# A change to a kernel

A Trainium2 kernel in raw Bass. Each change is traced through the code before it is run; then its result is given, and at the end why.

## The inputs

From the reference program:

~~~python
D_MODEL = 1024
BATCH = 1
SEQ = 256
DEPTH = 2
GRID_W = 64
CTX_LEN = 256
N_MIXERS = 2
HEAD_DIM = 64
NORM_EPS = 1e-6
ATTN_SCALE = HEAD_DIM ** -0.5
A_HEADS = 16
A_KV_HEADS = 4
A_GROUP = A_HEADS // A_KV_HEADS
A_WIDTH = A_HEADS * HEAD_DIM
A_KV_WIDTH = A_KV_HEADS * HEAD_DIM
A_IN = 2 * A_WIDTH + 2 * A_KV_WIDTH
ROPE_THETA = 10000.0
ROPE_AXIS_DIM = HEAD_DIM // 2
ROPE_HALF = ROPE_AXIS_DIM // 2
Q_BLOCK = 128
B_HEADS = 16
B_WIDTH = B_HEADS * HEAD_DIM
B_IN = 4 * B_WIDTH
WIN_R = 8
WIN_C = 16
N_A_LAYERS = (DEPTH + N_MIXERS - 1) // N_MIXERS
N_B_LAYERS = DEPTH // N_MIXERS
N_HEADS = 16
HEAD_DIM_2 = D_MODEL // N_HEADS
MOBA_BLOCK = 256
MOBA_TOPK = 3
N_BUCKETS = 32
MAX_DISTANCE = 128
D_FF = 2816
N_EXPERTS = 8
TOP_K = 2
D_FF_EXPERT = 3584
N_DENSE = (DEPTH + 1) // 2
N_MOE = DEPTH // 2
RMS_EPS = 1e-6
NEG_BIG = -1e30
_drawn_inputs = setup_inputs
def setup_inputs(seed=0):
    out = dict(first_inputs(seed))
    for name, value in second_inputs(seed + 1).items():
        if name != "x":
            out[name + "_2"] = value
    return out
def setup_inputs(seed=0):
    import zlib
    import numpy as np
    out = dict(_drawn_inputs(seed))
    spreads = {}
    factors = {'norm_g': 8.0,
     'a_q_norm_g': 4.456,
     'a_k_norm_g': 8.0,
     'b_rpb': 34.095,
     'final_norm_2': 7.937}
    for name, (base, spread) in spreads.items():
        noise = np.random.default_rng([zlib.crc32(name.encode()), seed]).standard_normal(out[name].shape)
        drawn = base * np.exp(spread * noise) if base else spread * noise
        out[name] = __import__('jax').numpy.asarray(drawn.astype(out[name].dtype))
    for name, factor in factors.items():
        out[name] = (out[name] * factor).astype(out[name].dtype)
    return out
~~~

## The kernel

This version passes the check below. Parts that the changes do not touch are left out, as marked.

~~~python
from contextlib import ExitStack
import numpy as np
import concourse.bass as bass
from concourse import mybir
ALU = mybir.AluOpType
ACT = mybir.ActivationFunctionType
AX = mybir.AxisListType
F32 = mybir.dt.float32
F32R = mybir.dt.float32r
I32 = mybir.dt.int32
U32 = mybir.dt.uint32
P = 128
D = 1024
CH = D // P
TOK = 256
TT = TOK // P
HEADS, HD = 16, 64
PAIRS = HEADS // 2
KVH = 4
GRID_W = 64
GROWS = TOK // GRID_W
# ... lines 22 to 24 left out
EXP, FE = 8, 3584
UW = 2048
NRAW, NSPLIT = 3, 3
NEG = -1e30
# ... lines 29 to 34 stand in the diff
NVEC = 112
def shape_constants():
    f = np.float32
    tok = np.arange(TOK)
    inv = f(10000.0) ** (-np.arange(0, 32, 2, dtype=f) / f(32))
    ang = np.stack([(tok // GRID_W).astype(f)[:, None] * inv, (tok % GRID_W).astype(f)[:, None] * inv], 1)
# ... lines 41 to 44 left out
    col = GRID_W - 1 - np.arange(P) % GRID_W
    c0 = np.clip(col - 8, 0, GRID_W - 16)[:, None]
    kc = np.arange(GRID_W)[None, :]
    near = np.where((kc >= c0) & (kc < c0 + 16), 0.0, NEG)
    strict = (k < q).astype(f)
    causal = np.concatenate([np.where(k <= P - 1 - q, 0.0, NEG),
# ... lines 51 to 60 left out
K_ID, K_NEAR, K_STRICT, K_NEGS, K_CAUSAL, K_END = 0, 128, 192, 320, 448, 832
def build(nc, A, out, dbg=None, stop=None):
# ... lines 63 to 68 left out
    units, at, unit_at = [], {}, {}
# ... lines 70 to 136 left out
    last_unit = {k: unit_at[k, len(v) - 1, 1] for k, v in blocks_of.items()}
# ... lines 138 to 141 left out
    with top:
        semaphores = {}
        def sem(name):
            if name not in semaphores:
                semaphores[name] = top.enter_context(nc.semaphore(name))
            return semaphores[name]
        def sb(name, shape, dt=F32, ctx=top):
            return ctx.enter_context(nc.sbuf_tensor(name, shape, dt))
        bank = [top.enter_context(nc.psum_tensor(f"bank{i}", [P, 512], F32)) for i in range(8)]
# ... lines 151 to 155 left out
        near, strict = ident[:, K_NEAR:K_STRICT], ident[:, K_STRICT:K_NEGS]
        negstrict, causal = ident[:, K_NEGS:K_CAUSAL], ident[:, K_CAUSAL:K_END]
        eye = ident[:, 0:P]
        vec_t = sb("vec_t", [P, NVEC])
        ones = sb("ones", [P, TOK])
        stat = sb("stat", [P, 16])
        qk_root = sb("qk_root", [P, 8])
        minus_half = sb("minus_half", [P, 8])
        diag = sb("diag", [P, 2 * TT, P])
        gate_b = sb("gate_b", [P, 2, D])
        route = sb("route", [P, 2 * P])
# ... lines 167 to 172 stand in the diff
        prob_t = sb("prob_t", [P, 2, 512], F32, ahead)
        work = sb("work", [P, 4, 512], F32, ahead)
        mod = sb("mod", [P, 2, 2 * CH, 2], F32, ahead)
        gain = sb("gain", [P, 2, CH, 2], F32, ahead)
        silu_c = sb("silu_c", [P, CH, 2], F32, ahead)
        negmax = sb("negmax", [P, 4, 4], F32, ahead)
        total = sb("total", [P, 4, 4], F32, ahead)
        inv = sb("inv", [P, 4, 4], F32, ahead)
        lay_a = ExitStack()
        ahead.enter_context(lay_a)
        q_a = sb("q_a", [P, PAIRS, 2 * TOK], F32, lay_a)
        k_a = sb("k_a", [P, KVH, 2 * TOK], F32, lay_a)
        v_a = sb("v_a", [P, 2 * TT, KVH * HD], F32, lay_a)
        z_a = sb("z_a", [P, CH, 2 * TOK], F32, lay_a)
# ... lines 187 to 190 left out
        c_parts = sb("c_parts", [P, CH, 4], F32R, lay_a)
        lay_a.close()
        lay_b = ExitStack()
        q_b = sb("q_b", [P, PAIRS, TOK], F32, lay_b)
# ... lines 195 to 207 stand in the diff
        hid_lo = sb("hid_lo", [P, 2, 512], F32R, lay_2)
        lay_2.close()
        ahead.close()
# ... lines 211 to 213 left out
        xe_hi = sb("xe_hi", [P, CH, P], F32R)
        xe_lo = sb("xe_lo", [P, CH, P], F32R)
# ... lines 216 to 252 left out
        def wait_used(eng, m):
            name, n = used_by[m]
            eng.wait_ge(sem(name), n)
# ... lines 256 to 264 left out
        def attention_plan():
            plans = {}
            ua = []
            for p in range(PAIRS):
# ... lines 269 to 271 left out
            for p in range(PAIRS):
                for par in range(2):
                    ua.append((2 * p + par, [(t, TOK + t * P, TOK, TOK, t * TOK) for t in range(TT)], PAIRS + p))
            plans["a"] = ua
            plans["b"] = [u for u in ua if u[2] < PAIRS]
            plans["s"] = [(h, [(0, 0, 0, P, 0), (1, P, 0, TOK, P)], h // 2) for h in range(HEADS)]
# ... lines 278 to 284 stand in the diff
        def key_operand(st, h, k0, n):
            par = h % 2 * HD
            if st == "a":
                return k_a[par:par + HD, h // 4, k0:k0 + n]
            return (k_b if st == "b" else k_2)[par:par + HD, h // 2, k0:k0 + n]
# ... lines 290 to 297 left out
        for role in ("transposed", "h_full", "h_hi", "h_lo"):
            signals[role] = {st: CH for st in whole}
        for role in ("negmax", "exp"):
            signals[role] = {st: len(plans[st]) for st in "abm"}
        for role in ("scores", "prob", "prob_turned", "prob_t", "mixed"):
            signals[role] = {st: len(plans[st]) for st in "absm"}
        for role in ("gated", "out_hi", "out_lo"):
            signals[role] = {st: plans[st][-1][2] + 1 for st in "absm"}
        stage_sem = {role: sem(role) for role in signals}
        def reached(st, role, n):
# ... lines 308 to 313 stand in the diff
            return bank[7 if l else 2 + cb % 2]
        def mod_row_of(cb):
            return mod_row[:] if cb < 4 else gate_row[:, (cb - 4) * 512:(cb - 3) * 512]
# ... lines 317 to 325 left out
        def _(sp):
            def load_unit(n):
                ap, a = units[n]
# ... lines 329 to 364 stand in the diff
                sp.dma_start(out[0].rearrange("(t p) d -> p t d", p=P), xs[:, 0:TT, :]).then_inc(sem("stored"), 16)
                sp.wait_ge(sem("stored"), 16)
                return
            def load_expert_unit(v, n, kind, j, half, e):
                if kind == 2:
                    src = A["e_w2_2"][0, e, j * 512:(j + 1) * 512, half * 512:(half + 1) * 512]
                else:
                    src = A["e_w1_2" if kind == 1 else "e_w3_2"][0, e, half * 512:(half + 1) * 512, j * 512:(j + 1) * 512]
                src = src.rearrange("a (c p) n -> p (a c) n", p=P) if len(src.shape) == 3 else src.rearrange("(c p) n -> p c n", p=P)
                sp.wait_ge(x_raw_free, v * NV + n + 1)
                sp.dma_start(ring6(raw, raw_x, n, 4), src).then_inc(x_landed[n % 6], 16)
# ... lines 376 to 384 left out
            sp.wait_ge(sem("routed"), 1)
# ... lines 386 to 393 left out
            sp.wait_ge(sem("y_done"), TT)
            sp.dma_start(out[0].rearrange("(t p) d -> p t d", p=P), xs[:, TT:2 * TT, :]).then_inc(sem("stored"), 16)
            sp.wait_ge(sem("stored"), 16)
        @block.scalar
        def _(act):
            state = {"split": 0}
            def load(dst, src, name, n=16):
                act.dma_start(dst, src).then_inc(sem(name), n)
# ... lines 402 to 430 left out
            nc.scalar.activation(prob[0:HEADS, 0, 0:T5W], bank[7][0:HEADS, 0:T5W], ACT.Copy).then_inc(sem("t5_copied"), 1)
            act.wait_ge(sem("t5_copied"), 1)
            act.dma_start(scratch, prob[0:HEADS, 0, 0:T5W]).then_inc(sem("t5_rows_stored"), 16)
# ... lines 434 to 439 left out
            def keep_mod_row(l, cb):
                wait_used(act, unit_at[f"mod{l}", cb, 1])
# ... lines 442 to 449 left out
            def norm(st, tiles, x_done, read_before):
                act.wait_ge(*x_done)
                act.wait_ge(sem("t5_rows_stored"), 16)
                for t in range(tiles):
                    if t:
                        act.wait_ge(*reached(st, "squares", t))
                    nc.scalar.activation(prob[:, 0:2, :].rearrange("p a n -> p (a n)"), xs[:, t, :], ACT.Square,
                                         accum_out=stat[:, t:t + 1]).then_inc(stage_sem["squares"], 1)
                if read_before is not None:
                    wait_used(act, read_before)
                for c in range(CH):
                    act.wait_ge(*reached(st, "h_full", c + 1))
                    nc.scalar.activation(h_hi[:, c, 0:tiles * P], work[:, c % 2, 0:tiles * P], ACT.Copy).then_inc(stage_sem["h_hi"], 1)
            def linear(name, blocks, per_block, evac, after=None):
                g0 = group_at[name]
                for cb in range(blocks):
                    split(unit_at[name, cb, 1] + 3)
# ... lines 467 to 469 left out
                        evac(cb, i, bank[g % 4]).then_inc(emptied["act"], 1)
                    if after:
                        after(cb)
            def attention(st):
# ... lines 474 to 495 stand in the diff
                                last = nc.scalar.activation(prob[:, i % 3, c0:c0 + nk], s[:, c0:c0 + nk], ACT.Exp,
# ... lines 497 to 506 stand in the diff
                        act.wait_ge(*reached(st, "prob_turned", u + 1))
                        if u >= 2:
                            act.wait_ge(*reached(st, "mixed", u - 1))
                        nc.scalar.activation(prob_t[:, u % 2, 0:w], bank[T_BANK[u % 2]][:, 0:w], ACT.Copy)\
                          .then_inc(stage_sem["prob_t"], 1)
                    u = i - lag - 2
                    if u in ends:
                        p = ends[u]
                        act.wait_ge(*reached(st, "gated", p + 1))
                        nc.scalar.activation(out_hi(p, h_hi), gated_slot(p), ACT.Copy).then_inc(stage_sem["out_hi"], 1)
            norm("n0", 4, (sem("x_landed"), 32), None)
            def evac_a(cb, i, b):
                if cb < 3:
# ... lines 520 to 522 left out
                    if cb < 2:
                        return nc.scalar.activation(prob[:, j % 3, :], b[:], ACT.Copy)
                    nc.scalar.activation(v_a[:, i, :], b[:, 256:512], ACT.Copy)
                    return nc.scalar.activation(prob[:, j % 3, 0:256], b[:, 0:256], ACT.Copy)
                return nc.scalar.activation(z_a[:, (cb - 3) * 4 + i, :], b[:], ACT.Silu)
            def turn_a(cb):
# ... lines 529 to 532 left out
                if 1 <= cb <= 3:
                    for tt in range(4):
                        j = 4 * (cb - 1) + tt
                        act.wait_ge(sem("a_qk_turned"), j + 1)
                        src = bank[4 + j % 3][:].rearrange("p (c t) -> p c t", c=4)
# ... lines 538 to 545 left out
            def out_hi(p, ring):
# ... lines 547 to 553 left out
            norm("n1", 4, (sem("a_x_done"), 8), last_unit["a_out"])
# ... lines 555 to 573 left out
            for t in range(TT):
                if t:
                    act.wait_ge(*reached("f1", "squares", t))
                nc.scalar.activation(prob[:, 0:2, :].rearrange("p a n -> p (a n)"), xs[:, t, :], ACT.Square,
                                     accum_out=stat[:, t:t + 1]).then_inc(stage_sem["squares"], 1)
            def evac_qkv(flip):
                def evac(cb, i, b):
                    c = cb % 2 * 4 + i
                    if cb < 2:
                        src = flipped(b) if flip else b[:, 0:TOK].rearrange("p (t n) -> p t n", t=TT)
# ... lines 584 to 589 left out
            norm("n2", 2, (sem("f1_x_done"), 2), last_unit["b_out"])
# ... lines 591 to 684 left out
        def _(dve):
            state = {"split": 0}
            last_count = {}
            def then(ins, name):
                last_count[name] = last_count.get(name, 0) + 1
                ins.then_inc(sem(name), 1)
                dve.wait_ge(sem(name), last_count[name])
# ... lines 692 to 719 left out
            def add_mod_bias(l, cb):
                dve.wait_ge(sem("mod_turned"), 4 * l + cb + 1)
                b = vec_t[:, V_BMOD + 24 * l + 4 * cb:V_BMOD + 24 * l + 4 * cb + 4]
                nc.vector.tensor_tensor(mod[:, l, 4 * cb:4 * cb + 4, :], mod_bank(l, cb)[:, 0:8].rearrange("p (c w) -> p c w", w=2),
                                        b.unsqueeze(2).broadcast_to([P, 4, 2]), ALU.add).then_inc(sem("mod_ready"), 1)
# ... lines 725 to 736 left out
            def roots(st, tiles):
                dve.wait_ge(*reached(st, "squares", tiles))
                v, r = stat[:, 4:4 + tiles], stat[:, 8:8 + tiles]
                nc.vector.tensor_scalar(v, stat[:, 0:tiles], 1.0 / D, EPS, ALU.mult, ALU.add).then_inc(stage_sem["mean"], 1)
                dve.wait_ge(*reached(st, "root", 1))
                return r
            def norm(st, tiles, scale, shift, read_before):
                r = roots(st, tiles)
                for t in range(tiles):
                    nc.vector.tensor_scalar(diag[:, t, :], eye, r[:, t:t + 1], None, ALU.mult).then_inc(stage_sem["diag"], 1)
# ... lines 747 to 749 left out
                def rest(c):
                    dve.wait_ge(*reached(st, "h_hi", c + 1))
                    dve.wait_ge(*reached(st, "h_full", c + 1))
                    nc.vector.tensor_tensor(h_lo[:, c, 0:width], work[:, c % 2, 0:width],
                                            h_hi[:, c, 0:width].bitcast(F32), ALU.subtract).then_inc(stage_sem["h_lo"], 1)
                for c in range(CH):
                    dve.wait_ge(*reached(st, "transposed", c + 1))
                    if c >= 2:
                        dve.wait_ge(*reached(st, "h_lo", c - 1))
# ... lines 759 to 766 left out
                    last.then_inc(stage_sem["h_full"], 1)
# ... lines 768 to 770 left out
            def add_gates(n0, n1):
                for n in range(n0, n1):
# ... lines 773 to 777 left out
                    g = gate_b[:, n // 2 % 2, n % 2 * 512:(n % 2 + 1) * 512]
                    nc.vector.tensor_tensor(g, bank[4 + n % 4][:], g, ALU.add).then_inc(sem("gate_ready"), 1)
            def attention(st, gate, read_before):
# ... lines 781 to 836 stand in the diff
                        dve.wait_ge(*reached(st, "mixed", u + 1))
                        if p >= 2:
                            dve.wait_ge(*reached(st, "out_hi", p - 1))
                            dve.wait_ge(*reached(st, "out_lo", p - 1))
                        b = bank[O_BANK[p % 2]]
                        o = work[:, 2 + p % 2, 0:TOK]
                        if gate:
                            ins = gate(p, b, o)
                        else:
                            ins = nc.vector.tensor_copy(o, b[:, 0:TOK])
                        ins.then_inc(stage_sem["gated"], 1)
                    u = i - lag - 3
                    if u in ends:
                        p = ends[u]
                        dst = h_lo[:, p % PAIRS, p // PAIRS * TOK:(p // PAIRS + 1) * TOK]
                        hi = h_hi[:, p % PAIRS, p // PAIRS * TOK:(p // PAIRS + 1) * TOK]
                        dve.wait_ge(*reached(st, "out_hi", p + 1))
# ... lines 854 to 859 stand in the diff
                    split(at[name] + 2 * cb + 4)
                    cols = slice(cb * 512, (cb + 1) * 512)
                    for t in range(tiles):
# ... lines 863 to 865 left out
                        if gates:
                            tmp = work[:, g % 2, :]
                            if g - g0 >= 2:
                                dve.wait_ge(sem(st + "_x_done"), g - g0 - 1)
                            ins = nc.vector.tensor_tensor(tmp, bank[g % 4][:], gate_b[:, gates(t), cols], ALU.mult)
                            ins.then_inc(emptied["dve"], 1)
                            dve.wait_ge(emptied["dve"], emptied_by(g)[1])
                            ins = nc.vector.tensor_tensor(x, x, tmp, ALU.add)
                        else:
                            ins = nc.vector.tensor_tensor(x, x, bank[g % 4][:], ALU.add)
# ... lines 876 to 880 left out
            for cb in range(5):
# ... lines 882 to 888 left out
                heads = 8 if cb < 2 else 4
                w = heads * HD
                for tt in range(4):
                    j = 4 * cb + tt
                    sq, qn = prob_t[:, 0, 0:w], work[:, 0, 0:w]
                    src = prob[:, j % 3, 0:w]
                    dst = qk_slot(j)
# ... lines 896 to 902 left out
                    nc.vector.tensor_scalar(v, ss, 1.0 / HD, EPS, ALU.mult, ALU.add).then_inc(sem("a_qk_mean"), 1)
                    dve.wait_ge(sem("a_qk_root"), j + 1)
                    ins = nc.vector.tensor_tensor(per_head(qn), per_head(src), r.unsqueeze(2).broadcast_to([P, heads, HD]), ALU.mult)
# ... lines 906 to 911 left out
                    if tt < TT:
# ... lines 913 to 920 left out
                        for a in range(2):
                            for half in range(2):
                                ins = nc.vector.tensor_tensor(o5[:, :, a, half, :], q5[:, :, a, 1 - half, :],
                                                              sgn[:, a, half, :].unsqueeze(1).broadcast_to([P, heads, 16]), ALU.mult)
                        then(ins, "a_qk_rotated")
                        for o in outs:
                            ins = nc.vector.tensor_tensor(o, per_head(t1), per_head(t2), ALU.add)
                    else:
                        for o in outs:
                            ins = nc.vector.tensor_tensor(o, per_head(qn), qk_g[:, kind, :].unsqueeze(1).broadcast_to([P, heads, HD]), ALU.mult)
# ... lines 931 to 960 left out
                  .then_inc(sem("f1_x_done"), 1)
            dve.wait_ge(sem("f1_x_done"), 2)
# ... lines 963 to 1061 left out
            for i in range(MAXOVER):
                link(nc.vector.scalar_tensor_tensor(over_hot[:, i, :], over[:, 3, :], float(i), over[:, 1, :], ALU.is_equal, ALU.mult))
                for q in range(6):
                    ins = nc.vector.tensor_tensor(over_tmp[:, i, q, :], over_hot[:, i, :], facts[:, q, :], ALU.mult)
# ... lines 1066 to 1068 left out
            for i in range(MAXOVER):
                ins = nc.vector.tensor_tensor(over_tmp[:, i, 0, :], over_hot[:, i, :], count, ALU.mult)
# ... lines 1071 to 1100 left out
            def visit(v, last):
                def turned(j):
                    dve.wait_ge(sem("act_hi_ready"), v * NJ + j + 1)
                    nc.vector.tensor_tensor(act_lo[:], bank[2][:], act_hi[:].bitcast(F32), ALU.subtract).then_inc(sem("act_lo_ready"), 1)
                for n, kind, j, half in visit_steps(last):
                    if half and kind == 1 and j:
                        turned(j - 1)
                    if half and kind == 3:
                        dve.wait_ge(x_split_free, v * NV + n + 7)
                        dve.wait_ge(sem("act_s_ready"), v * NJ + j + 1)
                        nc.vector.tensor_tensor(act_f[:], act_s[:], bank[1][:], ALU.mult).then_inc(sem("act_f_ready"), 1)
# ... lines 1112 to 1120 left out
                for i in range(4):
                    dve.wait_ge(sem("x_combined"), v * 4 + i + 1)
                    x = xs[:, i % 2, i // 2 * 512:(i // 2 + 1) * 512]
                    nc.vector.tensor_tensor(x, x, bank[(3, 6, 7, 2)[i]][:], ALU.add).then_inc(sem("x_added"), 1)
# ... lines 1125 to 1134 left out
        def _(pool):
            def root(st, tiles):
                pool.wait_ge(*reached(st, "mean", 1))
                nc.gpsimd.tensor_tensor(stat[:, 8:8 + tiles], stat[:, 4:4 + tiles], minus_half[:, 0:tiles], ALU.pow)\
                  .then_inc(stage_sem["root"], 1)
            pool.wait_ge(sem("ones_ready"), 2)
            root("n0", 4)
            for j in range(12):
                heads = 8 if j < 8 else 4
                pool.wait_ge(sem("a_qk_mean"), j + 1)
                nc.gpsimd.tensor_tensor(qk_root[:, 0:heads], stat[:, 8:8 + heads], minus_half[:, 0:heads], ALU.pow)\
# ... lines 1146 to 1148 left out
            pool.wait_ge(sem("a_x_done"), 8)
            pool.dma_start(gate_b[:, 0, :], bass.AP(A["b_mod"].tensor, 5 * D, [[0, P], [1, D]])).then_inc(sem("gate_bias_1_landed"), 16)
            pool.dma_start(gate_b[:, 1, :], bass.AP(A["final_norm_g"].tensor, 0, [[0, P], [1, D]]))\
                .then_inc(sem("final_gain_landed"), 16)
# ... lines 1153 to 1172 stand in the diff
            pool.dma_start(gate_b[:, 0, :], bass.AP(A["ffn_norm_2"].tensor, D, [[0, P], [1, D]])).then_inc(sem("ffn_gain_landed"), 16)
            pool.dma_start(gate_b[:, 1, :], bass.AP(A["final_norm_2"].tensor, 0, [[0, P], [1, D]])).then_inc(sem("last_gain_landed"), 16)
            pool.dma_start(route[:], A["route"]).then_inc(sem("route_landed"), 16)
            pool.dma_start(router_w[:], router.rearrange("(c p) e -> p c e", p=P)).then_inc(sem("route_landed"), 16)
# ... lines 1177 to 1179 left out
        def _(pe):
# ... lines 1181 to 1186 left out
            nc.tensor.transpose(bank[6][:, 0:NVEC], work[0:NVEC, 0, 0:P], eye[0:NVEC, 0:NVEC]).then_inc(sem("vec_turned"), 1)
# ... lines 1188 to 1190 left out
            def mod_unit(l, cb, half):
# ... lines 1192 to 1200 left out
                hi, lo = unit_view(w_hi, m, 4), unit_view(w_lo, m, 4)
# ... lines 1202 to 1221 left out
            def norm(st, tiles):
                pe.wait_ge(*reached(st, "diag", tiles))
                for c in range(CH):
                    if c >= 4:
                        pe.wait_ge(*reached(st, "h_lo", c - 3))
# ... lines 1227 to 1229 left out
                    last.then_inc(stage_sem["transposed"], 1)
                pe.wait_ge(*reached(st, "h_lo", CH))
            def linear(name, blocks, forms, after=None):
                g = group_at[name]
                for cb in range(blocks):
                    form = forms(cb)
                    for half in range(2):
                        m = unit_at[name, cb, half]
                        pe.wait_ge(lo_ready, m + 1)
                        hi, lo = unit_view(w_hi, m, 4), unit_view(w_lo, m, 4)
# ... lines 1240 to 1261 left out
            def attention(st):
                plan, lag = plans[st], LAG[st]
                starts, n = group_starts(st), len(plan)
                for i in range(n + lag + 1):
                    if i < n:
                        h, segs, _ = plan[i]
                        par = h % 2 * HD
                        ring = len(S_BANK[st])
                        if i >= ring:
                            if st == "s":
                                pe.wait_ge(sem("s_log_weight"), i - ring + 1)
                            else:
                                pe.wait_ge(*reached(st, "exp", i - ring + 1))
                        b = bank[S_BANK[st][i % len(S_BANK[st])]]
                        for t, q0, k0, nk, c0 in segs:
                            last = nc.tensor.matmul(b[:, c0:c0 + nk], query_operand(st, h, q0),
                                                    key_operand(st, h, k0, nk), start=True, stop=True)
                        last.then_inc(stage_sem["scores"], 1)
                    u = i - lag
                    if 0 <= u < n:
                        pe.wait_ge(*reached(st, "prob", u + 1))
# ... lines 1283 to 1290 stand in the diff
                        h, segs, p = plan[u]
                        par = h % 2 * HD
                        if u in starts and p >= 2:
                            pe.wait_ge(*reached(st, "gated", p - 1))
                        pe.wait_ge(*reached(st, "prob_t", u + 1))
                        b = bank[O_BANK[p % 2]]
                        for t, q0, k0, nk, c0 in segs:
                            for k in range(nk // P):
                                last = nc.tensor.matmul(b[par:par + HD, t * P:(t + 1) * P], value_operand(st, h, k0 // P + k),
                                                        prob_t[:, u % 2, c0 + k * P:c0 + (k + 1) * P],
                                                        start=(k == 0), stop=(k == nk // P - 1))
                        last.then_inc(stage_sem["mixed"], 1)
                pe.wait_ge(*reached(st, "out_lo", max(group_ends(st).values()) + 1))
# ... lines 1304 to 1342 left out
            pe.wait_ge(emptied["act"], emptied_by(group_at["b_in"] + 31)[1])
# ... lines 1344 to 1354 left out
            def ff_out(j):
# ... lines 1356 to 1358 left out
                hi, lo = unit_view(w_hi, m, 2), unit_view(w_lo, m, 2)
# ... lines 1360 to 1367 left out
            for j in range(HF):
                for kind in (1, 3):
# ... lines 1370 to 1374 left out
                    hi, lo = unit_view(w_hi, m, 8), unit_view(w_lo, m, 8)
# ... lines 1376 to 1413 left out
            before, every = route[:, 0:P], ones[:, 0:P]
# ... lines 1415 to 1428 left out
            def expert_unit(v, n, kind, j, half):
                pe.wait_ge(x_raw_free, v * NV + n + 7)
                hi, lo = ring6(w_hi, w_hi_x, n, 4), ring6(w_lo, w_lo_x, n, 4)
# ... lines 1432 to 1490 left out
def kernel(**inputs):
# ... lines 1492 to 1496 left out
    A = {k: nc.dram_tensor("in_" + k, a.shape, mybir.dt.from_np(a.dtype), kind="ExternalInput").ap() for k, a in arrays.items()}
# ... lines 1498 to 1501 left out
~~~

## The check

Each version is built for the chip and then run in the instruction-level simulator with its race detector on. The run must end, and the outputs must be finite and agree with the reference within bounds. A version can fail by a data race, a semaphore race, a deadlock, NaN or inf, wrong values, a read of memory that it has not written, or a refusal by the build. The simulator fills memory that was never written with NaN and refuses most reads of bytes that still belong to an earlier tile.

## Change 1, to the kernel above

~~~diff
--- before.py
+++ after.py
@@ -29,6 +29,7 @@
 EPS = 1e-6
 T5W = 384
 HF = FF // 256
+BIAS_RING = 8
 MAXOVER = 3
 UV = 42
 V_NORM, V_BMOD, V_MIX, V_FFN, V_C = 0, 16, 64, 80, 96
@@ -167,6 +168,8 @@
         spread = route[0:4, :]
         router_w = sb("router_w", [P, CH, EXP])
         ahead = ExitStack()
+        with ExitStack() as bias_place:
+            bias_b = sb("bias_b", [P, 2 * CH, 2 * TOK], F32, bias_place)
         h_hi = sb("h_hi", [P, CH, 2 * TOK], F32R, ahead)
         h_lo = sb("h_lo", [P, CH, 2 * TOK], F32R, ahead)
         prob = sb("prob", [P, 3, 512], F32, ahead)
@@ -195,13 +198,15 @@
         k_b = sb("k_b", [P, PAIRS, 2 * TOK], F32, lay_b)
         v_b = sb("v_b", [P, 2 * TT, D], F32, lay_b)
         z_b = sb("z_b", [P, CH, TOK], F32, lay_b)
-        bias_r = sb("bias_r", [P, 2, 2, TOK], F32, lay_b)
         lay_b.close()
         lay_2 = ExitStack()
         q_2 = sb("q_2", [P, PAIRS, TOK], F32, lay_2)
         k_2 = sb("k_2", [P, PAIRS, TOK], F32, lay_2)
         v_2 = sb("v_2", [P, TT, D], F32, lay_2)
-        bias_t = sb("bias_t", [P, 2, T5W], F32, lay_2)
+        bias_t = sb("bias_t", [P, BIAS_RING, T5W], F32, lay_2)
+        with ExitStack() as weights_place:
+            softplus = sb("softplus", [P, 4, 512], F32, weights_place)
+            stick = sb("stick", [P, 4, 512], F32, weights_place)
         hid_s = sb("hid_s", [P, 2, 512], F32, lay_2)
         hid_f = sb("hid_f", [P, 2, 512], F32, lay_2)
         hid_hi = sb("hid_hi", [P, 2, 512], F32R, lay_2)
@@ -278,7 +283,7 @@
             plans["m"] = plans["s"]
             return plans
         plans = attention_plan()
-        LAG = {"a": 2, "b": 2, "s": 3, "m": 2}
+        LAG = {"a": 2, "b": 2, "s": 5, "m": 2}
         def query_operand(st, h, q0):
             par = h % 2 * HD
             return {"a": q_a, "b": q_b}.get(st, q_2)[par:par + HD, h // 2, q0:q0 + P]
@@ -308,6 +313,13 @@
             stages = list(signals[role])
             return stage_sem[role], sum(signals[role][s] for s in stages[:stages.index(st)]) + n
         S_BANK, T_BANK, O_BANK = {"a": [4, 5, 6, 3], "b": [4, 5, 6, 3], "s": [4, 5, 6, 3], "m": [4, 5, 6, 3]}, [7, 0], [1, 2]
+        def near_bias(h):
+            c = TT * (h % BIAS_RING)
+            return bias_b[:, c:c + TT, TOK:2 * TOK]
+        def softplus_slot(h):
+            return softplus[:, h % 4, 0:T5W]
+        def weight_slot(h):
+            return stick[:, h % 4, 0:T5W]
         def qk_slot(j):
             return z_a[:, 4 + j % 4, :]
         def mod_bank(l, cb):
@@ -329,36 +341,41 @@
                 if n >= NRAW:
                     sp.wait_ge(lo_ready, n - NRAW + 1)
                 sp.dma_start(unit_view(raw, n, a), ap).then_inc(landed[n % NRAW], 16)
-            def load_near_bias():
+            def load_near_bias(heads):
                 rpb = A["b_rpb"].tensor
-                for h in range(HEADS):
-                    if h >= 2:
-                        sp.wait_ge(sem("b_bias_used"), 4 * (h // 2 - 1) + 3 + h % 2)
+                for h in heads:
+                    if h >= BIAS_RING:
+                        before = h - BIAS_RING
+                        sp.wait_ge(sem("b_bias_used"), 4 * (before // 2) + 3 + before % 2)
                     for t in range(TT):
                         for half in range(2):
                             r = 2 * t + 1 - half
                             src = bass.AP(rpb, h * RPB_R * RPB_C + (7 - r) * RPB_C + 15 - (GRID_W - 1),
                                           [[1, GRID_W], [RPB_C, GROWS], [1, GRID_W]])
-                            dst = bias_r[half * GRID_W:(half + 1) * GRID_W, h % 2, t, :]
+                            dst = near_bias(h)[half * GRID_W:(half + 1) * GRID_W, t, :]
                             sp.dma_start(dst.rearrange("p (r c) -> p r c", r=GROWS), src)\
-                              .then_inc(sem(f"near_bias_landed_{h % 2}"), 16)
-            def load_t5_bias():
+                              .then_inc(sem(f"bias_landed_{h % BIAS_RING}"), 16)
+            def load_t5_bias(heads):
                 sp.wait_ge(sem("t5_rows_stored"), 16)
-                for h in range(HEADS):
-                    if h >= 2:
-                        sp.wait_ge(sem("m_bias_used"), h - 1)
+                for h in heads:
+                    if h >= BIAS_RING:
+                        sp.wait_ge(sem("m_bias_used"), h - BIAS_RING + 1)
                     for t, c0, n in ((0, 0, P), (1, P, TOK)):
                         src = bass.AP(scratch.tensor, h * T5W + P * (1 - t), [[1, P], [1, n]])
-                        sp.dma_start(bias_t[:, h % 2, c0:c0 + n], src).then_inc(sem(f"t5_bias_landed_{h % 2}"), 16)
+                        sp.dma_start(bias_t[:, h % BIAS_RING, c0:c0 + n], src).then_inc(sem(f"bias_landed_{h % BIAS_RING}"), 16)
             for n in range(NS):
                 if (done("a") and n == at["b_in"] + 2) or (done("b") and n == at["qkv0"] + 2):
                     break
+                if n == at["b_out"]:
+                    wait_used(sp, unit_at["b_in", 5, 1])
+                    load_near_bias(range(BIAS_RING))
                 if n == at["b_out"] + 3:
-                    wait_used(sp, last_unit["b_in"])
-                    load_near_bias()
+                    load_near_bias(range(BIAS_RING, HEADS))
+                if n == at["o0"]:
+                    sp.wait_ge(sem("f1_x_done"), 2)
+                    load_t5_bias(range(BIAS_RING))
                 if n == at["o1"] + 3:
-                    wait_used(sp, last_unit["qkv1"])
-                    load_t5_bias()
+                    load_t5_bias(range(BIAS_RING, HEADS))
                 load_unit(n)
             if stop:
                 sp.wait_ge(sem({"a": "a_x_done", "b": "b_x_done", "f": "bank_emptied_dve"}[stop]), {"a": 8, "b": 4, "f": x_done_in("o1")[1]}[stop])
@@ -474,22 +491,24 @@
                 plan, lag = plans[st], LAG[st]
                 ends, n = group_ends(st), len(plan)
                 for i in range(n + lag + 3):
+                    if st == "s" and 4 <= i < n + 4:
+                        act.wait_ge(sem("s_log_weight"), i - 3)
+                        nc.scalar.activation(weight_slot(i - 4), weight_slot(i - 4), ACT.Exp).then_inc(stage_sem["prob"], 1)
                     if i < n:
                         h, segs, _ = plan[i]
                         s = bank[S_BANK[st][i % len(S_BANK[st])]]
                         if st != "s" and i >= 3:
                             act.wait_ge(*reached(st, "prob_turned", i - 2))
                         if st == "s":
-                            w = T5W
+                            a = softplus_slot(i)
                             act.wait_ge(*reached("s", "scores", i + 1))
-                            if i >= 2:
-                                act.wait_ge(sem("s_softplus"), i - 1)
-                            a = work[:, i % 2, 0:w]
-                            nc.scalar.activation(a, s[:, 0:w], ACT.Abs).then_inc(sem("s_abs"), 1)
+                            nc.scalar.activation(a, s[:, 0:T5W], ACT.Abs).then_inc(sem("s_abs"), 1)
                             act.wait_ge(sem("s_abs"), i + 1)
                             nc.scalar.activation(a, a, ACT.Exp, scale=-1.0).then_inc(sem("s_exp_abs"), 1)
-                            act.wait_ge(sem("s_exp_abs"), i + 1)
-                            nc.scalar.activation(a, a, ACT.Ln, bias=1.0).then_inc(sem("s_log1p"), 1)
+                            if i % 4 == 3:
+                                for k in range(i - 3, i + 1):
+                                    act.wait_ge(sem("s_exp_abs"), k + 1)
+                                    nc.scalar.activation(softplus_slot(k), softplus_slot(k), ACT.Ln, bias=1.0).then_inc(sem("s_log1p"), 1)
                         else:
                             act.wait_ge(*reached(st, "negmax", i + 1))
                             for j, (t, q0, k0, nk, c0) in enumerate(segs):
@@ -497,10 +516,6 @@
                                                             bias=negmax[:, i % 4, j:j + 1],
                                                             accum_out=total[:, i % 4, j:j + 1])
                             last.then_inc(stage_sem["exp"], 1)
-                    if st == "s" and 1 <= i <= n:
-                        act.wait_ge(sem("s_log_weight"), i)
-                        nc.scalar.activation(prob[:, (i - 1) % 3, 0:T5W], prob[:, (i - 1) % 3, 0:T5W],
-                                             ACT.Exp).then_inc(stage_sem["prob"], 1)
                     u = i - lag
                     if 0 <= u < n:
                         w = sum(x[3] for x in plan[u][1])
@@ -781,56 +796,7 @@
                 plan, lag = plans[st], LAG[st]
                 ends, n = group_ends(st), len(plan)
                 wait_used(dve, read_before)
-                for i in range(n + lag + 4):
-                    if i < n:
-                        h, segs, _ = plan[i]
-                        s = bank[S_BANK[st][i % len(S_BANK[st])]]
-                        dve.wait_ge(*reached(st, "scores", i + 1))
-                        if st == "s":
-                            w = T5W
-                            a = work[:, i % 2, 0:w]
-                            dve.wait_ge(sem("s_log1p"), i + 1)
-                            then(nc.vector.scalar_tensor_tensor(a, s[:, 0:w], 0.0, a, ALU.max, ALU.add), "s_full_softplus")
-                            a3 = a.rearrange("p (b k) -> p b k", b=3)[:, ::2, :]
-                            then(nc.vector.tensor_tensor(a3, a3, strict.unsqueeze(1).broadcast_to([P, 2, P]), ALU.mult),
-                                 "s_past_softplus")
-                            o = prob[:, i % 3, 0:w]
-                            if i >= 3:
-                                dve.wait_ge(*reached("s", "prob_turned", i - 2))
-                            nc.vector.tensor_tensor_scan(o[:, P - 1::-1], ones[:, 0:P], a[:, P - 1::-1], 0.0, ALU.mult, ALU.add)
-                            ins = nc.vector.tensor_tensor_scan(o[:, w - 1:P - 1:-1], ones[:, 0:TOK], a[:, w - 1:P - 1:-1], 0.0,
-                                                               ALU.mult, ALU.add)
-                            ins.then_inc(sem("s_softplus"), 1)
-                            dve.wait_ge(sem("s_softplus"), i + 1)
-                            then(nc.vector.tensor_tensor(o, s[:, 0:w], o, ALU.subtract), "s_unmasked")
-                            o3 = o.rearrange("p (b k) -> p b k", b=3)[:, ::2, :]
-                            nc.vector.tensor_tensor(o3, o3, negstrict.unsqueeze(1).broadcast_to([P, 2, P]), ALU.add)\
-                              .then_inc(sem("s_log_weight"), 1)
-                        else:
-                            if st == "b":
-                                dve.wait_ge(sem("b_bias_ready"), h + 1)
-                                ins = nc.vector.tensor_tensor(s[:, 0:TOK], s[:, 0:TOK], bias_r[:, h % 2, segs[0][0], :], ALU.add)
-                                ins.then_inc(sem("b_bias_used"), 1)
-                                dve.wait_ge(sem("b_bias_used"), i + 1)
-                            if st == "m":
-                                dve.wait_ge(sem("m_bias_ready"), h + 1)
-                                ins = nc.vector.tensor_tensor(s[:, 0:T5W], s[:, 0:T5W], bias_t[:, h % 2, :], ALU.add)
-                                ins.then_inc(sem("m_bias_used"), 1)
-                                dve.wait_ge(sem("m_bias_used"), i + 1)
-                            if i >= 4:
-                                dve.wait_ge(*reached(st, "exp", i - 3))
-                            for j, (t, q0, k0, nk, c0) in enumerate(segs):
-                                last = nc.vector.tensor_reduce(negmax[:, i % 4, j:j + 1], s[:, c0:c0 + nk], AX.X, ALU.max, negate=True)
-                            last.then_inc(stage_sem["negmax"], 1)
-                    u = i - 1
-                    if st != "s" and 0 <= u < n:
-                        segs = plan[u][1]
-                        dve.wait_ge(*reached(st, "exp", u + 1))
-                        then(nc.vector.reciprocal(inv[:, u % 4, 0:len(segs)], total[:, u % 4, 0:len(segs)]), "inv")
-                        for j, (t, q0, k0, nk, c0) in enumerate(segs):
-                            pr = prob[:, u % 3, c0:c0 + nk]
-                            last = nc.vector.tensor_scalar(pr, pr, inv[:, u % 4, j:j + 1], None, ALU.mult)
-                        last.then_inc(stage_sem["prob"], 1)
+                def finish(i):
                     u = i - lag - 2
                     if u in ends:
                         p = ends[u]
@@ -854,6 +820,59 @@
                         dve.wait_ge(*reached(st, "gated", p + 1))
                         nc.vector.tensor_tensor(dst, work[:, 2 + p % 2, 0:TOK], hi.bitcast(F32), ALU.subtract)\
                           .then_inc(stage_sem["out_lo"], 1)
+                for i in range(n + lag + 4):
+                    if st == "s":
+                        finish(i)
+                    if i < n:
+                        h, segs, _ = plan[i]
+                        s = bank[S_BANK[st][i % len(S_BANK[st])]]
+                        dve.wait_ge(*reached(st, "scores", i + 1))
+                        if st == "s":
+                            w = T5W
+                            a, o = softplus_slot(i), weight_slot(i)
+                            dve.wait_ge(sem("s_log1p"), i + 1)
+                            then(nc.vector.scalar_tensor_tensor(a, s[:, 0:w], 0.0, a, ALU.max, ALU.add), "s_full_softplus")
+                            a3 = a.rearrange("p (b k) -> p b k", b=3)[:, ::2, :]
+                            then(nc.vector.tensor_tensor(a3, a3, strict.unsqueeze(1).broadcast_to([P, 2, P]), ALU.mult),
+                                 "s_past_softplus")
+                            if i >= 4:
+                                dve.wait_ge(*reached("s", "prob_turned", i - 3))
+                            nc.vector.tensor_tensor_scan(o[:, P - 1::-1], ones[:, 0:P], a[:, P - 1::-1], 0.0, ALU.mult, ALU.add)
+                            ins = nc.vector.tensor_tensor_scan(o[:, w - 1:P - 1:-1], ones[:, 0:TOK], a[:, w - 1:P - 1:-1], 0.0,
+                                                               ALU.mult, ALU.add)
+                            ins.then_inc(sem("s_softplus"), 1)
+                            dve.wait_ge(sem("s_softplus"), i + 1)
+                            then(nc.vector.tensor_tensor(o, s[:, 0:w], o, ALU.subtract), "s_unmasked")
+                            o3 = o.rearrange("p (b k) -> p b k", b=3)[:, ::2, :]
+                            nc.vector.tensor_tensor(o3, o3, negstrict.unsqueeze(1).broadcast_to([P, 2, P]), ALU.add)\
+                              .then_inc(sem("s_log_weight"), 1)
+                        else:
+                            if st == "b":
+                                dve.wait_ge(sem("b_bias_ready"), h + 1)
+                                ins = nc.vector.tensor_tensor(s[:, 0:TOK], s[:, 0:TOK], near_bias(h)[:, segs[0][0], :], ALU.add)
+                                ins.then_inc(sem("b_bias_used"), 1)
+                                dve.wait_ge(sem("b_bias_used"), i + 1)
+                            if st == "m":
+                                dve.wait_ge(sem("m_bias_ready"), h + 1)
+                                ins = nc.vector.tensor_tensor(s[:, 0:T5W], s[:, 0:T5W], bias_t[:, h % BIAS_RING, :], ALU.add)
+                                ins.then_inc(sem("m_bias_used"), 1)
+                                dve.wait_ge(sem("m_bias_used"), i + 1)
+                            if i >= 4:
+                                dve.wait_ge(*reached(st, "exp", i - 3))
+                            for j, (t, q0, k0, nk, c0) in enumerate(segs):
+                                last = nc.vector.tensor_reduce(negmax[:, i % 4, j:j + 1], s[:, c0:c0 + nk], AX.X, ALU.max, negate=True)
+                            last.then_inc(stage_sem["negmax"], 1)
+                    u = i - 1
+                    if st != "s" and 0 <= u < n:
+                        segs = plan[u][1]
+                        dve.wait_ge(*reached(st, "exp", u + 1))
+                        then(nc.vector.reciprocal(inv[:, u % 4, 0:len(segs)], total[:, u % 4, 0:len(segs)]), "inv")
+                        for j, (t, q0, k0, nk, c0) in enumerate(segs):
+                            pr = prob[:, u % 3, c0:c0 + nk]
+                            last = nc.vector.tensor_scalar(pr, pr, inv[:, u % 4, j:j + 1], None, ALU.mult)
+                        last.then_inc(stage_sem["prob"], 1)
+                    if st != "s":
+                        finish(i)
             def residual(name, st, tiles, gates):
                 g0 = group_at[name]
                 for cb in range(2):
@@ -1153,20 +1172,24 @@
             root("n1", 4)
             pool.wait_ge(sem("constants_landed"), 32)
             for h in range(HEADS):
-                pool.wait_ge(sem(f"near_bias_landed_{h % 2}"), 64 * (h // 2 + 1))
-                b = bias_r[:, h % 2, :, :].rearrange("p t (r c) -> p (t r) c", c=GRID_W)
-                nc.gpsimd.tensor_tensor(b, b, near.unsqueeze(1).broadcast_to([P, TT * GROWS, GRID_W]), ALU.add)\
+                pool.wait_ge(sem(f"bias_landed_{h % BIAS_RING}"), 64 * (h // BIAS_RING + 1))
+                b = near_bias(h).rearrange("p t (r c) -> p t r c", c=GRID_W)
+                nc.gpsimd.tensor_tensor(b, b, near.unsqueeze(1).unsqueeze(1).broadcast_to([P, TT, GROWS, GRID_W]), ALU.add)\
                   .then_inc(sem("b_bias_ready"), 1)
             if done("b"):
                 return
             root("f1", TT)
             root("n2", TT)
             root("n3", TT)
+            def mask_t5(heads):
+                for h in heads:
+                    loads = 64 * (HEADS // BIAS_RING) + 32 * (h // BIAS_RING + 1)
+                    pool.wait_ge(sem(f"bias_landed_{h % BIAS_RING}"), loads)
+                    nc.gpsimd.tensor_tensor(bias_t[:, h % BIAS_RING, :], bias_t[:, h % BIAS_RING, :], causal, ALU.add)\
+                      .then_inc(sem("m_bias_ready"), 1)
+            mask_t5(range(BIAS_RING))
             root("n4", TT)
-            for h in range(HEADS):
-                pool.wait_ge(sem(f"t5_bias_landed_{h % 2}"), 32 * (h // 2 + 1))
-                nc.gpsimd.tensor_tensor(bias_t[:, h % 2, :], bias_t[:, h % 2, :], causal, ALU.add)\
-                  .then_inc(sem("m_bias_ready"), 1)
+            mask_t5(range(BIAS_RING, HEADS))
             if done("f"):
                 return
             pool.wait_ge(sem("f1_x_done"), 2)
@@ -1283,8 +1306,9 @@
                         if u >= 2:
                             pe.wait_ge(*reached(st, "prob_t", u - 1))
                         w = sum(x[3] for x in plan[u][1])
+                        source = weight_slot(u) if st == "s" else prob[:, u % 3, :]
                         for k in range(w // P):
-                            last = nc.tensor.transpose(bank[T_BANK[u % 2]][:, k * P:(k + 1) * P], prob[:, u % 3, k * P:(k + 1) * P], eye)
+                            last = nc.tensor.transpose(bank[T_BANK[u % 2]][:, k * P:(k + 1) * P], source[:, k * P:(k + 1) * P], eye)
                         last.then_inc(stage_sem["prob_turned"], 1)
                     u = i - lag - 1
                     if 0 <= u < n:
~~~

### Trace

1. The diff, in order.
 - `BIAS_RING = 8` is a new constant.
 - `bias_b` [P,16,512] F32 is opened and closed before `h_hi` and `h_lo`, so it shares their bytes.
 - `bias_r` goes, `bias_t` grows to 8 slots, and `softplus` and `stick` [P,4,512] share bytes with the `hid_*` tiles.
 - `LAG["s"]` goes from 3 to 5.
 - `near_bias`, `softplus_slot` and `weight_slot` are new helpers.
 - SP: near-bias loads at `b_out` and `b_out+3`, T5 loads at `o0` and `o1+3`, on semaphores `bias_landed_0..7`.
 - ACT: in stage "s" the weight Exp comes 4 units later, and Ln runs in batches of four.
 - DVE: `finish(i)` runs first in each trip for "s", last otherwise; the "s" body uses the new slots.
 - Pool: new landed counts, a 4-D mask operand, and `mask_t5` split around `root("n4", TT)`.
 - PE: the transpose source in "s" is `weight_slot(u)`.

2. Does the new memory fit? `bias_b` is 16*512*4 = 32 KiB, and `h_hi` plus `h_lo` are 16+16 KiB. `lay_b` falls from 52 to 48 KiB. `lay_2` becomes 8+8+8+12+16 = 52 KiB; `softplus` plus `stick` are 16 KiB, as are the four `hid_*` tiles. The peak of these two layouts stays at 52 KiB.

3. Does a near-bias load overwrite live `h_hi`/`h_lo`? `near_bias(h)` touches only columns 256:512 of chunks 2*(h%8) and the next. SP first does `wait_used(sp, unit_at["b_in", 5, 1])`. Blocks 0..5 hold q, k and v, and the last two hold z, whose tile `z_b` has TOK columns; the PE operand lines are left out. Stage "b" writes its outputs at `p // PAIRS * TOK` = 0, the low half, and `norm("n2", 2, ...)` is two tiles wide. On the printed lines the halves stay apart. Each reader uses `bias_b` after the DMA wrote it under that name.

4. Are the landed counts right? Near bias gives 4 DMAs of 16 = 64 per head, two heads per slot, so 64 and 128. T5 gives 32 per head: 128+32 = 160 and 128+64 = 192, as `loads` computes. The T5 loads begin after `f1_x_done` reaches 2, which follows all "b" bias use, so the two uses of one semaphore do not mix. Reuse for h = 8 waits on `b_bias_used` 3 (before = 0), the old formula with a longer ring. For T5, h = 8 waits on `m_bias_used` 1. Each wait takes all the loads of its head, which agrees with the Trainium skill's DMA page: only the full increment says the data landed.

5. Can SP's new waits block? At `n == at["b_out"]` all 16 `b_in` units are already issued, and use of unit 11 needs none after 15. At `o0`, `f1_x_done` depends on `b_out` and a split lookahead of 2 units into `qkv0`, all issued. Both close. The Pool operand [P,2,4,64] is SBUF with three free dims, and the mask broadcast has steps 0, 0, 1.

6. Stage "s", first trips. Are the slots safe? ACT at i = 4 waits `s_log_weight` 1 before it reuses softplus slot 0; DVE's scans on that slot precede that increment. Weight slot 0 is rewritten by DVE at i = 4 after `reached("s", "prob_turned", 1)`, which follows the PE transpose. The ring of score banks [4,5,6,3] holds four units: PE at i = 4 waits `s_log_weight` 1. ACT runs Abs and Exp for 0..3, then at i = 3 gives `s_log1p` 4.

7. Does the second batch come through? DVE does heads 0..3. ACT at i = 4..6 gets `s_log_weight` 1..3; at i = 7 it gets 4 and `scores` 8 and runs Ln for 4..7, so `s_log1p` is 8. The PE side needs for i = 7 only `s_log_weight` 4, `prob` 3 and `prob_t` 2, all given by ACT up to i = 6. DVE then does heads 4..7: head 7 waits `prob_turned` 4, made by PE at i = 8 from `prob` 4 (ACT i = 7) with `s_log_weight` 5. This goes through.

8. Does output handling fit the batching? ACT's tail has `u = i - lag - 2`, `if u in ends:`, `act.wait_ge(*reached(st, "gated", p + 1))`. With lag 5, u = i - 7. The plan for "s" has pair `h // 2`, and `signals` counts 8 `gated` marks for it, so pair 0 ends at u = 1 and pair 1 at u = 3 (the body of `group_ends` is left out; one mark per pair fits that count). ACT therefore waits for `gated` 1 at i = 8 and for `gated` 2 at i = 10.

9. Who gives `gated` 1? DVE `finish(8)`, where u = 8-7 = 1. It stands before head 8's `dve.wait_ge(sem("s_log1p"), i + 1)`, so it needs only `mixed` 2, from PE at i = 7. ACT passes i = 8 and, with no pair ending there, i = 9.

10. Who gives `gated` 2? DVE `finish(10)`, u = 3. DVE reaches trip 10 only after the bodies of trips 8 and 9. Head 8 waits `s_log1p` 9. The sole producer of that count is the loop `for k in range(i - 3, i + 1)` under `if i % 4 == 3`, next entered at ACT i = 11. ACT must first leave i = 10, whose tail waits for `gated` 2.

11. The cycle, then: ACT at i = 10 waits for DVE trip 10; DVE in trip 8 waits for `s_log1p` 9 (value is 8); ACT would raise it only at i = 11. Could ACT stall earlier instead, or another engine release it? At i = 9 ACT needs `s_log_weight` 6 and `scores` 10 (PE wants `s_log_weight` 6); at i = 10, `s_log_weight` 7 and `scores` 11 (PE wants 7). DVE has already given 8. So ACT does arrive, and neither PE nor Pool raises `gated` or `s_log1p`. Moving `finish` first covered the pair that ends with trip 8, not the one at trip 10. Both engines take their queues in order (the Trainium skill's PSUM page calls the ScalarE and VectorE queues strict FIFO), so neither can skip its wait.

12. The remaining places: stages "a", "b" and "m" keep lag 2 and `finish` last, so their order is unchanged. PE's `source` choice matches the writer in each stage.

13. Weighing: memory sharing, counts and SP waits close on printed lines. The wait cycle in stage "s" is met on every schedule, before any output is stored, so the forecast is a hang between ACT and DVE at the third Ln batch.

Verdict before the run: it deadlocks (chance of passing: 4 in 100).

### Result

The version deadlocked.

~~~text
DeadlockException: Deadlock detected!
simulate(): machine quiescent with 36 timeline(s) still parked — deadlock:
  core 0 I-10260: parked on SemWait { wait: SyncWait { sync_type: semaphore, id: 175, ant_name: Some("s_log_weight"), wait_mode: sem_ge_imm, wait_value: Some(9), wait_reg: None }, receive_overhead_ns: 29 }
  core 0 I-2292: parked on SemWait { wait: SyncWait { sync_type: semaphore, id: 134, ant_name: Some("gated"), wait_mode: sem_ge_imm, wait_value: Some(26), wait_reg: None }, receive_overhead_ns: 8 }
[cut]
~~~

## Trying a fix

Steps 10 and 11 found this fault. `gated` 26 is 16 for "a", 8 for "b" and 2 for "s": ACT's tail at i = 10. `s_log_weight` 9 is likely PE at i = 12. Delaying ACT's wait past the Ln at i = 11 is needed; lag alone moves both sides.

~~~diff
--- before.py
+++ after.py
@@ -491,5 +491,6 @@
                 plan, lag = plans[st], LAG[st]
                 ends, n = group_ends(st), len(plan)
-                for i in range(n + lag + 3):
+                behind = 4 if st == "s" else 2
+                for i in range(n + lag + behind + 1):
                     if st == "s" and 4 <= i < n + 4:
                         act.wait_ge(sem("s_log_weight"), i - 3)
@@ -525,5 +526,5 @@
                         nc.scalar.activation(prob_t[:, u % 2, 0:w], bank[T_BANK[u % 2]][:, 0:w], ACT.Copy)\
                           .then_inc(stage_sem["prob_t"], 1)
-                    u = i - lag - 2
+                    u = i - lag - behind
                     if u in ends:
                         p = ends[u]
~~~

In "s", ACT now waits for `gated` p+1 at i = 2p+10, while DVE gives it at trip 2p+8. For p = 1 that is i = 12, after the Ln batch at 11. DVE's `out_hi` wait at trip 2p+9 needs only `s_log_weight` 2p+7, already given. The last pair falls at i = 24, inside the longer range. Left-out helpers, and a fault in the unreached dense part or stage "m", remain the risk. Chance of passing: 86 in 100.

The patched version passed the check.

The pass confirms that the patch cures the cycle and that the rest of the change holds; the patched version was not run on a chip. Each "s" pair's `out_hi` now comes two trips later. Delaying ACT "is needed" is too strong: giving `gated` 2 before DVE's body of trip 8, and the matching mark likewise in each later batch, would do. `out_hi` "needs only `s_log_weight` 2p+7" is false: that ACT trip also waits for `gated` p+1 and `prob_turned` 2p+6.

## Why change 1 failed

The rule comes from the code: `s_log1p` is raised only under `if i % 4 == 3`, and each engine takes its waits in order, so no scalar wait before the batch may depend on a vector body that needs it. Before the change Ln followed each unit's Exp in the same trip, so no batch stood between them. A chip would hang too (not run), since its queues are in order.

The trace in hindsight. The forecast was right. Steps 10 and 11 decided it. Step 8 left the body of `group_ends` open; the `gated` count in the message settles the pair it assumed.

Step 7 is false in one phrase: it lists "`s_log_weight` 4, `prob` 3 and `prob_t` 2, all given by ACT up to i = 6". `s_log_weight` is raised by the vector engine; only the other two come from the scalar engine. The conclusion stands.

Step 3 rested on left-out lines for which blocks hold q, k, v and z. The patched version keeps the memory sharing and passes the check.

To carry over. When an in-order engine starts producing a signal in batches, take each wait in its loop that precedes the next batch and check that the engine serving it does not first need, itself or through another engine, a count from that batch; test every trip of the batch period, not just the first.
